# A change to a kernel

A Trainium2 kernel in raw Bass. Each change is traced through the code before it is run; then its result is given, and at the end why.

## The inputs

From the reference program:

~~~python
D_MODEL = 2048
BATCH = 1
SEQ = 256
DEPTH = 1
DEC_BATCH = 8
DEC_SEQ = 8
PAST_LEN = 2048
PAGE_SIZE = 128
HG_HEADS = 8
HG_DK = 128
HG_DV = 128
HG_WIDTH = HG_HEADS * HG_DV
HG_CHUNK = 64
DA_HEADS = 8
DA_DH = 64
DA_DV = 2 * DA_DH
DA_WIDTH = DA_HEADS * DA_DV
N_BUCKETS = 32
REL_MAX_DISTANCE = 128
Q_BLOCK = 128
D_FF = ((8 * D_MODEL // 3 + 255) // 256) * 256
RMS_EPS = 1e-6
NEG_INF = -1e30
_IN_SIZES = (HG_HEADS * HG_DK, HG_HEADS * HG_DK, HG_WIDTH, HG_WIDTH,
             2 * DA_HEADS * DA_DH, 2 * DA_HEADS * DA_DH, DA_WIDTH, D_MODEL, D_MODEL)
IN_SPLIT_POINTS = tuple(int(s) for s in np.cumsum(_IN_SIZES)[:-1])
N_IN = int(sum(_IN_SIZES))
kernel_name = 'hgrn2_diffattn_gated_hybrid_step'
_drawn_inputs = setup_inputs
def setup_inputs(seed: int = 0) -> dict:
    key = jax.random.key(seed)
    ks = jax.random.split(key, 26)
    n_pages = PAST_LEN // PAGE_SIZE
    n_used = DEC_BATCH * n_pages
    n_pool = n_used + max(1, n_used // 4)
    f32 = jnp.float32
    def nrm(k, shape, scale):
        return jax.random.normal(k, shape, f32) * scale
    def gain(k, shape):
        return 1.0 + 0.02 * jax.random.normal(k, shape, f32)
    page_table = jax.random.permutation(ks[5], n_pool)[:n_used].reshape(DEC_BATCH, n_pages).astype(jnp.int32)
    return {
        'x_prompt': nrm(ks[0], (BATCH, SEQ, D_MODEL), 1.0),
        'x_sample': nrm(ks[1], (DEC_BATCH, DEC_SEQ, D_MODEL), 1.0),
        'cache_k': nrm(ks[2], (DEPTH, n_pool, PAGE_SIZE, 2 * DA_HEADS, DA_DH), 1.0),
        'cache_v': nrm(ks[3], (DEPTH, n_pool, PAGE_SIZE, DA_HEADS, DA_DV), 1.0),
        'state_hgrn': nrm(ks[4], (DEPTH, DEC_BATCH, HG_HEADS, HG_DK, HG_DV), 0.5),
        'page_table': page_table,
        'norm_mix_pre': gain(ks[6], (DEPTH, D_MODEL)),
        'norm_mix_post': gain(ks[7], (DEPTH, D_MODEL)),
        'norm_ffn_pre': gain(ks[8], (DEPTH, D_MODEL)),
        'norm_ffn_post': gain(ks[9], (DEPTH, D_MODEL)),
        'w_in': nrm(ks[10], (DEPTH, D_MODEL, N_IN), D_MODEL ** -0.5),
        'hg_lb_logits': nrm(ks[11], (DEPTH + 1, HG_HEADS * HG_DK), 0.1),
        'hg_norm_w': gain(ks[12], (DEPTH, HG_DV)),
        'da_lambda_q1': nrm(ks[13], (DEPTH, DA_DH), 0.1),
        'da_lambda_k1': nrm(ks[14], (DEPTH, DA_DH), 0.1),
        'da_lambda_q2': nrm(ks[15], (DEPTH, DA_DH), 0.1),
        'da_lambda_k2': nrm(ks[16], (DEPTH, DA_DH), 0.1),
        'da_subln_w': gain(ks[17], (DEPTH, DA_DV)),
        'rel_bias_table': nrm(ks[18], (N_BUCKETS, 2 * DA_HEADS), 0.5),
        'w_branch_hg': nrm(ks[19], (DEPTH, HG_WIDTH, D_MODEL), HG_WIDTH ** -0.5),
        'w_branch_da': nrm(ks[20], (DEPTH, DA_WIDTH, D_MODEL), DA_WIDTH ** -0.5),
        'w_out': nrm(ks[21], (DEPTH, D_MODEL, D_MODEL), D_MODEL ** -0.5),
        'w_ffn_up': nrm(ks[22], (DEPTH, D_MODEL, 2 * D_FF), D_MODEL ** -0.5),
        'w_ffn_down': nrm(ks[23], (DEPTH, D_FF, D_MODEL), D_FF ** -0.5),
    }
def setup_inputs(seed=0):
    import zlib
    import numpy as np
    out = dict(_drawn_inputs(seed))
    spreads = {}
    factors = {'norm_mix_post': 3.429,
     'norm_ffn_pre': 3.44,
     'norm_ffn_post': 4.814,
     'hg_norm_w': 6.201,
     'da_subln_w': 4.38}
    for name, (base, spread) in spreads.items():
        noise = np.random.default_rng([zlib.crc32(name.encode()), seed]).standard_normal(out[name].shape)
        drawn = base * np.exp(spread * noise) if base else spread * noise
        out[name] = jnp.asarray(drawn.astype(out[name].dtype))
    for name, factor in factors.items():
        out[name] = (out[name] * factor).astype(out[name].dtype)
    return out
~~~

## The kernel

This version passes the check below. Parts that the changes do not touch are left out, as marked.

~~~python
from contextlib import ExitStack
import concourse.bass as bass
from concourse import mybir
ALU = mybir.AluOpType
ACT = mybir.ActivationFunctionType
AX_X = mybir.AxisListType.X
F32 = mybir.dt.float32
F32R = mybir.dt.float32r
I32 = mybir.dt.int32
P = 128
D_MODEL, D_FF = 2048, 5632
SEQ, NB, NQ = 256, 8, 8
T = SEQ + NB * NQ
HEADS, MAPS, DH, DV = 8, 16, 64, 128
PAGE, PAGES, POOL = 128, 16, 160
PAST = PAGE * PAGES
CHUNK, CHUNKS = 64, T // 64
# ... lines 18 to 20 left out
LAM_INIT = 0.2
# ... lines 22 to 25 left out
BIAS_L = 384
# ... lines 27 to 34 left out
LAST = NB - 1
# ... lines 36 to 39 left out
        self.use, self.ahead = {}, {}
# ... lines 41 to 66 left out
class Steps:
    def __init__(self, sem, names, lead=0):
        self.sem, self.names, self.lead, self.next = sem, names.split(), lead, 0
    def at(self, rnd, name):
        return len(self.names) * (rnd + self.lead) + self.names.index(name) + 1
    def begin(self):
        self.next = 0
    def done(self, ins, name):
        assert self.names[self.next] == name, (self.names[self.next], name)
        self.next += 1
        ins.then_inc(self.sem, 1)
    def last(self, rnd):
        return self.at(rnd, self.names[-1])
def build(nc, xT, ck, cv, st, pt, w_in, w_hg, w_da, w_out, w_up, w_dn, nrm, hgw, lbl, lamv,
          table, c_ident, c_scan, c_causal, c_own, c_pick, c_hot, c_coef,
          y_T, k_T, v_T, h_p, h_s):
    with ExitStack() as ctx:
        def sb(name, shape, dt=F32, where=None):
            return (where or ctx).enter_context(nc.sbuf_tensor(name, shape, dt))
        def sem(name):
            return ctx.enter_context(nc.semaphore(name))
# ... lines 88 to 92 left out
        ident = sb("ident", [P, P])
# ... lines 94 to 96 left out
        hg_w = sb("hg_w", [P, 2])
# ... lines 98 to 100 left out
        cf = sb("cf", [P, 1])
        neg_lam = sb("neg_lam", [P, 1])
        lam_s = sb("lam_s", [P, 8])
        pages = sb("pages", [1, NB * PAGES], I32)
        o_all = sb("o_all", [P, KT, T])
        o_hg, o_da = o_all[:, 0:HEADS, :], o_all[:, HEADS:, :]
        stage = [sb(f"stage{j}", [P, 4, T]) for j in range(2)]
        ps = ctx.enter_context(nc.psum_tensor("ps", [P, 8, 512], F32))
        at_ring = ExitStack()
        raw_all = sb("raw", [P, RING, 1024], F32, at_ring)
        raw = [raw_all[:, j, :] for j in range(RING)]
        at_in = ExitStack()
        x_hi = sb("x_hi", [P, KT, T], F32R, at_in)
        x_lo = sb("x_lo", [P, KT, T], F32R, at_in)
# ... lines 115 to 122 stand in the diff
        at_x = ExitStack()
        x_sq = [sb(f"x_sq{j}", [P, 2, T], F32, at_x) for j in range(3)]
        x_raw = sb("x_raw", [P, KT, T], F32, at_x)
        v_all = sb("v_all", [NB * NQ, HEADS * DV], F32, at_x)
# ... lines 127 to 133 left out
        at_r = ExitStack()
        mq, mk, mv = (sb(n, [P, T], F32, at_r) for n in ("mq", "mk", "mv"))
        s0 = sb("s0", [P, NB, DV], F32, at_r)
# ... lines 137 to 144 left out
        mxk = sb("mxk", [P, 6], F32, at_r)
        l_all = sb("l_all", [P, 2], F32, at_r)
        w_row = sb("w_row", [P, 1], F32, at_r)
        mx = sb("mx", [P, 4], F32, at_r)
# ... lines 149 to 155 stand in the diff
        kin = sb("kin", [P, T], F32, at_h)
        fg = sb("fg", [P, T], F32, at_h)
# ... lines 158 to 175 stand in the diff
        v_new = sb("v_new", [NQ, HEADS * DV], F32, at_mix)
        o_rows = sb("o_rows", [P, 2 * DV], F32, at_mix)
        o_second = sb("o_second", [P, HEADS, NQ], F32, at_mix)
        n_sq = sb("n_sq", [P, T + SEQ], F32, at_mix)
# ... lines 180 to 219 left out
        set_out = sem("set_out")
# ... lines 221 to 223 left out
        const_ready = sem("const_ready")
        x_landed = [sem(f"x_landed{q}") for q in range(8)]
        gain_landed = sem("gain_landed")
# ... lines 227 to 233 stand in the diff
        head_landed = sem("head_landed")
# ... lines 235 to 242 stand in the diff
        page_used = sem("page_used")
        mix_landed = sem("mix_landed")
        v_n_landed = sem("v_n_landed")
        k_pe = Steps(sem("k_pe"), "new s0 s1 s2 s3 ss", 1)
        k_act = Steps(sem("k_act"), "q silu g0 g1 g2 g3 p sq sh rt rt_da", 1)
        k_vec = Steps(sem("k_vec"), "new silu m0 m1 m2 near m3 mx nmx r w sl rs on og rs_da da", 1)
        v_pe = Steps(sem("v_pe"), "pt pn new ot", 1)
        v_act = Steps(sem("v_act"), "p0 pn o ot", 1)
        v_vec = Steps(sem("v_vec"), "p1 o", 1)
        q_zero = sem("q_zero")
        d_pe = Steps(sem("d_pe"), "ss")
        d_act = Steps(sem("d_act"), "h6 hh sq rt dh0 dh1")
        d_vec = Steps(sem("d_vec"), "l6 hl r n dl0 dl1")
        b_act = Steps(sem("b_act"), "e0 e1 e2 e3 hi0 hi1")
        b_vec = Steps(sem("b_vec"), "yh0 yh1 yd0 sum0 lo0 yd1 sum1 lo1")
        gate_landed = [sem(f"gate_landed{b}") for b in range(4)]
        x_back = sem("x_back")
        m_act = Steps(sem("m_act"), "c0 c1 c2 c3 sq")
        m_vec = Steps(sem("m_vec"), "part sum", 1)
        e_pe = Steps(sem("e_pe"), "ss rs")
        l_act = Steps(sem("l_act"), "q0 c0 q1 c1 q2 c2 q3 c3")
        l_vec = Steps(sem("l_vec"), "s0 s1 s2")
        e_act = Steps(sem("e_act"), "rt ha rs h0 h1 sq0 h2 h3 sq1 h4 h5 sq2 h6 h7 sq3 rt2")
        e_vec = Steps(sem("e_vec"), "rs na xa n0 x0 la l0 n1 x1 n2 x2 l1 n3 x3 l2 n4 x4 l3 n5 x5 l4"
                      " t0 n6 x6 l5 n7 x7 l6 t1 l7 t2 t3 sum rs2")
        e_pe2 = Steps(sem("e_pe2"), "ss")
        f_act = Steps(sem("f_act"), "e")
        f_vec = Steps(sem("f_vec"), "g gs u act")
        down_done = sem("down_done")
        g_act = Steps(sem("g_act"), "c0 c1 c2 c3 c4 c5 c6 c7 q0 q1 w")
        g_vec = Steps(sem("g_vec"), "p0 s0 p1 s1")
        t_act = Steps(sem("t_act"), "q0 w0 q1 w1 q2 w2 q3 w3 q4 w4 q5 w5 q6 w6 q7 w7")
        t_vec = Steps(sem("t_vec"), "s0 s1 s2 s3 s4 s5 s6")
        y_pe = Steps(sem("y_pe"), "ss rs p0 p1 p2 p3 p4")
        y_act = Steps(sem("y_act"), "rt y0 y1 y2 y3 y4")
        y_vec = Steps(sem("y_vec"), "rs n0 n1 n2 n3 n4 m5 y5 m6 y6 m7 y7 m8 y8")
# ... lines 279 to 283 left out
        def load(sp, r, slot, src, first=False):
            if not first:
                sp.wait_ge(lo_ready, r - RAW + 1)
            sp.dma_start(raw[slot][:, :], src).then_inc(raw_landed[slot], 16)
        def split_hi(act, r, slot, use, first=False):
# ... lines 289 to 291 left out
            act.activation(w_hi[slot % HALVES][:, :], raw[slot][:, :], ACT.Copy).then_inc(hi_ready, 1)
# ... lines 293 to 297 left out
        def first_hi(act, r, slot, use):
# ... lines 299 to 301 left out
            act.activation(w_hi[slot % HALVES][:, :], raw[slot][:, :], ACT.Copy).then_inc(hi_ready, 1)
# ... lines 303 to 308 left out
        def round_hi(act, r, kind, q):
# ... lines 310 to 312 left out
            act.activation(w_hi[q % HALVES][:, :], raw[ring_of(r).slot[kind, q]][:, :], ACT.Copy).then_inc(hi_ready, 1)
# ... lines 314 to 326 left out
        def products(pe, r, slot, xh, xl, bank, q, nq, free, by_bank=True):
# ... lines 328 to 337 left out
            for m in range(4):
# ... lines 339 to 341 left out
                for c in range(2):
                    first, last = q == 0 and c == 0, q == nq - 1 and c == 1
# ... lines 344 to 367 left out
        def in_products(pe, r, q, free, bank=0):
            products(pe, r, q, lambda c: x_hi[:, 2 * q + c, :], lambda c: x_lo[:, 2 * q + c, :], bank, q, 8, free)
        NT = [(0, P), (P, P), (2 * P, CHUNK)]
        ROOT_AT = [(0, 0), (1, 0), (0, 1)]
        def token_sums(pe, c, src, bank, at, **flags):
            b, col = ROOT_AT[c]
            for j in range(NT[c][1] // 32):
                t0 = NT[c][0] + 32 * j
# ... lines 376 to 404 left out
        def head_loads(pool, h):
            pool.wait_ge(h_pe.sem, h_pe.at(h - 1, "vk"))
            pool.wait_ge(h_vec.sem, h_vec.at(h - 1, "nmax"))
            for dst, tile in ((mq, DQT), (mk, DKT), (mv, DVT)):
                pool.dma_start(dst[:, :], uT[bass.ds(tile + h, 1)].rearrange("a p t -> (a p) t")).then_inc(head_landed, 16)
# ... lines 410 to 413 left out
        def state_load(pool, h):
            pool.wait_ge(h_vec.sem, h_vec.at(h, "nmax"))
            pool.dma_start(s0[:, :, :], st.rearrange("b h p v -> h p b v")[
                bass.ds(h, 1)].rearrange("a p b v -> (a p) b v")).then_inc(s0_landed, 16)
        def read_set(dve, s, to, stored, bank=0):
            dve.wait_ge(stage_free, stored)
            for m in range(4):
                bank_ready(dve, s, m, 8 * s + 8)
                dve.tensor_tensor(stage[to][:, m, :], ps[:, bank + m, 0:T], rs_all[:, :], ALU.mult).then_inc(set_out, 1)
        def hg_set(h):
            return FIRST - 1 + 2 * h
        def gate_set(g):
            return FIRST + 2 * g
        def act_head(act, q, h):
            x = stage[0]
            if q == 1:
                h_act.begin()
                act.wait_ge(set_out, 4 * hg_set(h) + 2)
                act.wait_ge(h_pool.sem, h_pool.last(h - 1))
                h_act.done(act.activation(kin[:, :], x[:, 1, :], ACT.Sigmoid), "ef")
            if q == 2:
                act.wait_ge(h_pe.sem, h_pe.at(h, "vk"))
                h_act.done(act.activation(v_tok[:, :, :], ps[:, 6, 0:2 * P].rearrange("p (c d) -> p c d", c=2),
                                          ACT.Copy), "tok")
                act.wait_ge(h_vec.sem, h_vec.at(h, "kin"))
                h_act.done(act.activation(lg[:, :], fg[:, :], ACT.Ln), "lg")
# ... lines 440 to 446 stand in the diff
                    for b, (c0, c1) in enumerate(((0, P), (P, 3 * P))):
                        k = 2 * m + b
                        ins = act.activation(s_at[:, m, c0:c1], s_at[:, m, c0:c1], ACT.Exp,
                                             bias=nmx[:, k:k + 1], accum_out=sm[:, k:k + 1])
# ... lines 451 to 474 stand in the diff
                dve.wait_ge(h_vec.sem, h_vec.at(h, name))
# ... lines 476 to 481 stand in the diff
                h_vec.done(dve.tensor_scalar(kin[:, :], fg[:, :], -1.0, 1.0, ALU.mult, ALU.add), "kin")
                dve.wait_ge(h_pe.sem, h_pe.at(h, "scores"))
                for m in range(2):
# ... lines 485 to 494 left out
                h_vec.done(dve.tensor_scalar(nmx[:, :], mx[:, :], -1.0, None, ALU.mult), "nmax")
            if q == 2:
                dve.wait_ge(h_act.sem, h_act.at(h, "lg"))
                chain(dve.tensor_tensor_scan(G[:, :], scan_keep[:, :], lg[:, :], 0.0, ALU.mult, ALU.add), "G")
                for t0, k, n in ((0, SEQ // CHUNK, CHUNK), (SEQ, NB, NQ)):
                    g = G[:, t0:t0 + k * n].rearrange("p (k n) -> p k n", n=n)
                    ins = dve.tensor_tensor(lg[:, t0:t0 + k * n].rearrange("p (k n) -> p k n", n=n),
                                            g[:, :, n - 1:n].broadcast_to([P, k, n]), g, ALU.subtract)
                h_vec.done(ins, "Gd")
# ... lines 504 to 511 stand in the diff
                chain(dve.tensor_scalar(rc[:, 2:4], rc[:, 2:4], neg_lam[:, 0:1], None, ALU.mult), "rcl")
                spans = ((0, P), (P, 3 * P))
                for b, (c0, c1) in enumerate(spans):
# ... lines 515 to 520 left out
            def new_state(b, bank):
                for k in range(4 * b, 4 * b + 4):
                    last = SEQ + NQ * k + NQ - 1
                    ins = dve.scalar_tensor_tensor(s0[:, k, :], s0[:, k, :], eG[:, last:last + 1],
# ... lines 525 to 547 stand in the diff
                                           ps[:, 4, 0:T]), "o")
            if q == 10:
                dve.wait_ge(h_pe.sem, h_pe.at(h, "ds_s"))
# ... lines 551 to 563 stand in the diff
                pe.wait_ge(head_landed, HEAD_LOADS * (h + 1))
                pe.wait_ge(v_vec.sem, v_vec.last(h - 1))
                for m in range(2):
                    own_q, own_k = mq[DH * m:DH * m + DH, :], mk[DH * m:DH * m + DH, :]
                    pe.matmul(ps[:, 4 + m, 0:P], own_q[:, 0:P], own_k[:, 0:P], start=True, stop=True)
                    ins = pe.matmul(ps[:, 4 + m, P:3 * P], own_q[:, P:SEQ], own_k[:, 0:SEQ], start=True, stop=True)
                h_pe.done(ins, "scores")
                for j in range(2):
                    ins = pe.transpose(ps[:, 6, j * P:(j + 1) * P], mv[:, j * P:(j + 1) * P], ident[:, :])
# ... lines 573 to 624 stand in the diff
            pool.wait_ge(set_out, 4 * s + 4)
            pool.dma_start(uT[bass.ds(tile, 4)].rearrange("c p t -> p c t"), stage[at][:, :, :]).then_inc(u_stored, 16)
        HEAD_STORES = 16 * 2
        def pool_head(pool, h):
# ... lines 629 to 635 stand in the diff
            if ahead is None:
                return
            back, kind, q = ahead
            rnd = r + back
# ... lines 640 to 647 left out
        def sync_round(sp, r):
            ring, page_of = ring_of(r), {}
            for kind, q in ring.slot:
                slot = ring.slot[kind, q]
                if kind in "KV":
# ... lines 653 to 655 left out
                    src = (ck if kind == "K" else cv)[bass.ds(page, 1)].rearrange("a p n -> (a p) n")
                else:
                    src = (branch_w(0, q) if kind == "D" and isinstance(r, int) and r == LAST
                           else w_granule(w_in, q, gate_set(r) if kind == "A" else hg_set(r + 1)))
                freed(sp, r, ring.ahead[kind, q])
                sp.dma_start(raw[slot][:, :], src).then_inc(raw_landed[slot], 16)
        def act_pages(act, r, what):
            if what == "q":
# ... lines 664 to 666 left out
                for m in range(2):
                    own = slice(DH * m, DH * m + DH)
# ... lines 669 to 682 left out
            elif what == "sq":
                act.wait_ge(h_vec.sem, h_vec.at(r, "o"))
# ... lines 685 to 694 left out
            elif what == "silu":
                act.wait_ge(set_out, 4 * hg_set(r) + 4)
                k_act.done(act.activation(n_e[:, :], stage[0][:, 3, :], ACT.Sigmoid), "silu")
            elif what == "p0":
                act.wait_ge(v_pe.sem, v_pe.at(r, "pt"))
# ... lines 700 to 712 left out
        def vec_pages(dve, r, what):
            def chain(ins, name):
                k_vec.done(ins, name)
                dve.wait_ge(k_vec.sem, k_vec.at(r, name))
# ... lines 717 to 739 left out
                dve.wait_ge(v_pe.sem, v_pe.at(r, "pt"))
# ... lines 741 to 1014 left out
        def act_pair(act, i):
            for k in range(8 if i == 0 else 0, 16):
# ... lines 1017 to 1021 left out
                if i == 0 and k == 8:
                    act_gate_in(act, 0, 0)
                    for b in range(2):
                        act.wait_ge(d_vec.sem, d_vec.at(0, "n"))
                        d_act.done(act.activation(in_halves(br_hi[1][:, half[b], :]), by_parity(o_da[:, half[b], :]), ACT.Copy,
                                                  scale=1.0 - LAM_INIT), f"dh{b}")
# ... lines 1028 to 1033 left out
        def act_samples(act):
# ... lines 1035 to 1039 left out
            d_act.done(act.activation(s_smp.rearrange("p (b t) -> p b t", b=4), ps[:, 0:4, T:T + P], ACT.Sqrt,
                                      scale=1.0 / DV, bias=eps_c[:, 0:1]), "rt")
# ... lines 1042 to 1174 left out
        def pe_last_set(pe):
# ... lines 1176 to 1179 left out
            for m in range(4):
                for q in qs:
                    wh = w_hi[q % HALVES][:, :].rearrange("p (c m k) -> p c m k", c=2, m=4)
                    wl = w_lo[q % HALVES][:, :].rearrange("p (c m k) -> p c m k", c=2, m=4)
                    for c in range(2):
                        k, last = 2 * q + c, q == 7 and c == 1
# ... lines 1186 to 1207 left out
        def act_hidden(act, j, at=0):
# ... lines 1209 to 1223 left out
        def vec_hidden(dve, j, at=0):
# ... lines 1225 to 1242 left out
        def vec_ffn_squares(dve, part):
            def add(a, b, name):
# ... lines 1245 to 1275 left out
        def pe_first_hidden(pe):
# ... lines 1277 to 1287 left out
            for i, (q, part) in enumerate(FIRST_UP):
# ... lines 1289 to 1291 left out
                    pe.wait_ge(e_act.sem, e_act.at(0, "rs"))
# ... lines 1293 to 1299 left out
                if i == GATE_END:
                    pe.wait_ge(e_vec.sem, e_vec.at(0, "sum"))
                    for e in range(2):
                        own = slice(T // 2 * e, T // 2 * e + T // 2)
# ... lines 1304 to 1309 left out
        def down(eng, do, end=None):
            for pas in range(2):
                def one(k, q, i, do):
# ... lines 1313 to 1452 left out
        def vec_rest(dve):
# ... lines 1454 to 1465 left out
            def chain(ins, name, st=e_vec):
                st.done(ins, name)
                dve.wait_ge(st.sem, st.at(0, name))
# ... lines 1469 to 1471 left out
            dve.wait_ge(e_pe.sem, e_pe.at(0, "rs"))
# ... lines 1473 to 1491 left out
            dve.wait_ge(e_act.sem, e_act.at(0, "rs"))
# ... lines 1493 to 1531 left out
            dve.wait_ge(y_pe.sem, y_pe.at(0, "rs"))
# ... lines 1533 to 1543 left out
        def pe_rest(pe):
# ... lines 1545 to 1555 left out
            pe.wait_ge(e_vec.sem, e_vec.at(0, "rs"))
# ... lines 1557 to 1561 left out
            def down_granule(pas, k, r, slot, use, q):
# ... lines 1563 to 1565 left out
                for m in range(8):
# ... lines 1567 to 1571 left out
                    add = dict(start=False, stop=q > 3, skip_group_check=q > 3)
# ... lines 1573 to 1578 left out
            def down_end(pas, k, r, slot, use, q):
# ... lines 1580 to 1582 left out
                for m in range(8):
                    c = slice(P * m, P * m + P)
                    for back in range(MERGED - 1, -1, -1):
                        at = (slot - back) % HALVES
                        xh, xl = paired(hid_hi[at][:, :]), paired(hid_lo[at][:, :])
                        add = dict(start=False, stop=True, skip_group_check=True)
# ... lines 1589 to 1606 left out
            pe.wait_ge(y_vec.sem, y_vec.at(0, "rs"))
            y_pe.done(spread_roots(pe, 0), "rs")
            pe.matmul(ps[:, 3, 0:T], ident[:, :], o_all[:, 3, :], start=True, stop=True)
            for b in range(len(Y_BANKS)):
# ... lines 1611 to 1617 left out
                for g in range(Y_PARTS[b][1] - Y_PARTS[b][0]):
                    ins = pe.matmul(ps[:, Y_BANKS[b] + g, 0:T], ident[:, :], ffn[:, 2 * b + g, :], start=False, stop=True,
                                    skip_group_check=True)
# ... lines 1621 to 1642 left out
        def _(act):
            for steps in (h_act, k_act, v_act):
                act.sem_inc(steps.sem, len(steps.names))
            act.wait_ge(u_vec.sem, u_vec.at(0, "ones"))
            act.activation(lam_s[:, 6:7], eps_c[:, 0:1], ACT.Copy)
            act.wait_ge(gain_landed, 16)
            for q in range(8):
# ... lines 1650 to 1654 left out
                if q > 2:
                    act.wait_ge(u_vec.sem, u_vec.at(0, f"a{q - 2}"))
                u_act.done(act.activation(x_sq[q and 1 + q % 2][:, :, :], x_raw[:, 2 * q:2 * q + 2, :], ACT.Square), f"s{q}")
                if q == 6:
                    act.wait_ge(u_vec.sem, u_vec.at(0, "lb_d"))
                    u_act.done(act.activation(lb_t[:, 3:5, :], lb_t[:, 3:5, :], ACT.Exp), "lb_e")
                    act.wait_ge(u_vec.sem, u_vec.at(0, "lam_d"))
# ... lines 1662 to 1672 left out
            for n in range(SETS_U - 1, FIRST):
# ... lines 1674 to 1676 left out
                act.activation(v_all[:, 512 * v:512 * v + 512], ps[0:NB * NQ, 4 + v, :], ACT.Copy).then_inc(new_v_kept, 1)
# ... lines 1678 to 1685 left out
        def _(dve):
            def chain(ins, name):
                u_vec.done(ins, name)
                dve.wait_ge(u_vec.sem, u_vec.at(0, name))
# ... lines 1690 to 1703 left out
                u_vec.done(dve.tensor_reduce(lam_s[:, 0:2], lam_p[:, :, :], AX_X, ALU.add), "lam_d")
            def lower_bounds_end():
                dve.wait_ge(u_act.sem, u_act.at(0, "lam_e"))
                chain(dve.tensor_tensor(lb_t[:, 5, :], lb_t[:, 3, :], lb_t[:, 4, :], ALU.add), "lb_s")
# ... lines 1708 to 1714 stand in the diff
                chain(dve.scalar_tensor_tensor(cf[:, :], lam_s[:, 5:6], coef[:, 1:2], coef[:, 0:1],
                                               ALU.mult, ALU.add), "cf")
            for q in range(8):
# ... lines 1718 to 1730 left out
            u_vec.done(dve.tensor_copy(bias_vec[:, :], ps[0:MAPS, 6, 0:BIAS_L]), "bias_vec")
            lower_bounds_end()
            for q in range(AHEAD):
# ... lines 1734 to 1739 stand in the diff
                    if q == max(first, 2):
                        read_set(dve, n - 1, at, n, bank)
                    split_lo(dve, 8 * n + q, q)
# ... lines 1743 to 1754 left out
        def _(pe):
            for steps in (h_pe, k_pe, v_pe):
                pe.sem_inc(steps.sem, len(steps.names))
            def plain(n, v=None):
                for q in range(8):
                    in_products(pe, 8 * n + q, q, lambda m: pe.wait_ge(set_out, 4 * n + m - 3))
                    if q == 3 and v is not None:
                        pe.wait_ge(set_out, 4 * n)
# ... lines 1763 to 1765 left out
            pe.wait_ge(u_vec.sem, u_vec.at(0, "ones"))
            keep_going(pe, 13)
            for q in range(8):
                entry_products(pe, q)
                if q == 6:
                    pe.wait_ge(const_landed, CONSTS)
                    pe.wait_ge(u_vec.sem, u_vec.at(0, "tab"))
                    u_pe.done(pe.matmul(ps[0:MAPS, 6, 0:BIAS_L], tab[:, :], hot[:, :], start=True, stop=True), "bias")
            pe.wait_ge(u_vec.sem, u_vec.at(0, "sum"))
            u_pe.done(pe.matmul(ps[:, 7, 0:T], ones[:, :], x_sum[:, :], start=True, stop=True), "ss")
            def second_set_free(m):
                if m == 2:
                    pe.wait_ge(u_vec.sem, u_vec.at(0, "bias_vec"))
# ... lines 1779 to 1782 left out
            for q in range(8):
                in_products(pe, 16 + q, q, lambda m: pe.wait_ge(set_out, m + 1))
# ... lines 1785 to 1794 left out
        def _(pool):
            pool.sem_inc(h_pool.sem, 1)
            pool.sem_inc(stage_free, 2)
# ... lines 1798 to 1804 stand in the diff
                if n == 1:
                    pool.wait_ge(u_vec.sem, u_vec.at(0, "bias_vec"))
                    pool.dma_start(bias_rows, bias_vec[:, :].unsqueeze(1).broadcast_to([MAPS, P, BIAS_L])).then_inc(bias_stored, 16)
                pool.wait_ge(u_stored, 16 * n + 16)
                pool.sem_inc(stage_free, 1)
            for dst, tile in ((q_all, DQT), (k_all, DKT)):
                pool.dma_start(dst[:, :, :], uT[tile:tile + 8].rearrange("c p t -> p c t")[:, :, SEQ:T]).then_inc(mix_landed, 16)
            pool.wait_ge(bias_stored, 16)
            head_loads(pool, 0)
            rows = [[P * BIAS_L, MAPS]]
            pool.dma_start(near[:, :], bass.AP(bias_rows.tensor, P - 1, rows + [[BIAS_L - 1, NQ], [1, NEAR]])).then_inc(mix_landed, 16)
            pool.dma_start(far[:, :], bass.AP(bias_rows.tensor, 0, rows + [[BIAS_L, NQ], [1, 2]])).then_inc(mix_landed, 16)
# ... lines 1817 to 1819 left out
            for dst, tile in ((k_T, DKT), (v_T, DVT)):
                pool.dma_start(dst.rearrange("c p t -> (c p) t"), uT[tile:tile + 8].rearrange("c p t -> (c p) t")).then_inc(copied, 16)
# ... lines 1822 to 1832 left out
def kernel(**inputs):
# ... lines 1834 to 1839 left out
    def blocks(w):
# ... lines 1841 to 1844 left out
    both = [t.reshape(2, HEADS, DH).transpose(1, 0, 2).reshape(-1) for t in (dq, dk)]
    hg = np.stack([t.reshape(HEADS, P) for t in (hq, hf, hi, ho)], 1).reshape(-1)
    gate = np.stack([t.reshape(4, 512) for t in (gh, gd)], 1).reshape(-1)
    turns = np.stack([gate.reshape(NB, 512), np.roll(hg.reshape(HEADS, 512), -1, 0)], 1).reshape(-1)[:-512]
    columns = np.concatenate(both + [dv, hg[:512], turns])
    scan = np.ones((P, T), np.float32)
# ... lines 1851 to 1871 stand in the diff
    arrays = {
        "xT": np.concatenate([a["x_prompt"][0], a["x_sample"].reshape(NB * NQ, D_MODEL)]).T.reshape(KT, P, T),
        "ck": a["cache_k"][0].reshape(POOL, PAGE, 2, HEADS, DH).transpose(0, 2, 4, 3, 1).reshape(POOL, P, HEADS * PAGE),
# ... lines 1875 to 1880 left out
        "hgw": np.stack([a["hg_norm_w"][0], a["da_subln_w"][0]], 1),
        "lbl": np.stack([cols(v) for v in a["hg_lb_logits"]], 1),
        "lamv": np.stack([a[f"da_lambda_{k}"][0] for k in ("q1", "k1", "q2", "k2")])[None],
# ... lines 1884 to 1890 stand in the diff
            "h_s": (NB, HEADS, P, DV)}
    nc = bacc.Bacc("TRN2", target_bir_lowering=False, num_devices=1)
    arrays = {k: np.ascontiguousarray(v) for k, v in arrays.items()}
# ... lines 1894 to 1904 left out
~~~

## The check

Each version is built for the chip and then run in the instruction-level simulator with its race detector on. The run must end, and the outputs must be finite and agree with the reference within bounds. A version can fail by a data race, a semaphore race, a deadlock, NaN or inf, wrong values, a read of memory that it has not written, or a refusal by the build. The simulator fills memory that was never written with NaN and refuses most reads of bytes that still belong to an earlier tile.

## Change 1, to the kernel above

~~~diff
--- before.py
+++ after.py
@@ -115,8 +115,7 @@
         scan_keep = sb("scan_keep", [P, T], F32, at_in)
         rs_all = sb("rs_all", [P, T], F32, at_in)
         causal = sb("causal", [P, T], I32, at_in)
-        own = sb("own", [CHUNK, NB // 2], F32, at_in)
-        pick = sb("pick", [P, 32], F32, at_in)
+        own = sb("own", [P, NB // 2], F32, at_in)
         lb_t = sb("lb_t", [P, 8, HEADS], F32, at_in)
         lb, omlb = lb_t[:, 6, :], lb_t[:, 7, :]
         aT = sb("aT", [P, T], F32, at_in)
@@ -149,7 +148,11 @@
         nmx = sb("nmx", [P, 4], F32, at_r)
         sm = sb("sm", [P, 4], F32, at_r)
         rc = sb("rc", [P, 4], F32, at_r)
-        state = sb("state", [P, 4, DV], F32, at_r)
+        state = sb("state", [P, 2, DV], F32, at_r)
+        s_mid = sb("s_mid", [P, DV], F32, at_r)
+        q_pad = sb("q_pad", [P, 4, 3 * NQ], F32, at_r)
+        i_smp = sb("i_smp", [P, 4, 2, 2 * NQ], F32, at_r)
+        kd_smp = sb("kd_smp", [P, 4, 2, 2 * NQ], F32, at_r)
         s_all = sb("s_all", [P, PAST + NQ], F32, at_r)
         n_e = sb("n_e", [P, T], F32, at_r)
         at_h = ExitStack()
@@ -158,18 +161,21 @@
         lg = fg
         G = sb("G", [P, T], F32, at_h)
         eG = sb("eG", [P, T], F32, at_h)
-        kg = sb("kg", [P, T], F32, at_h)
         kd = fg
-        qg = sb("qg", [P, T], F32, at_h)
+        qg_all = sb("qg_all", [P, T + CHUNK], F32, at_h)
+        qg = qg_all[:, 0:T]
         v_tok = sb("v_tok", [P, 2, P], F32, at_h)
         i_tok = sb("i_tok", [P, 3, DV], F32, at_h)
         kd_tok = sb("kd_tok", [P, 3, P], F32, at_h)
-        o_s0 = sb("o_s0", [P, 2, DV], F32, at_h)
-        i_own = sb("i_own", [CHUNK, NB // 2, DV], F32, at_h)
+        i_own = sb("i_own", [P, NB // 2, DV], F32, at_h)
         s_at = sb("s_at", [P, 2, 3 * P], F32, at_h)
         pd2 = sb("pd2", [P, 3 * P], F32, at_h)
         pd = sb("pd", [P, 3 * P], F32, at_h)
         pdt = pd2.rearrange("p (c k) -> p c k", c=3)
+        e_neg = pd2[:, 0:T]
+        kg = sb("kg", [P, 4 * P], F32, at_h)
+        KG_AT = {0: 0, 1: 128, 2: 192, 3: 320}
+        KG_PAIR, KG_SMP = {1: 64, 3: 256}, 384
         at_h.close()
         at_mix = ExitStack()
         p_keys = sb("p_keys", [P, PAGES, P], F32, at_mix)
@@ -227,7 +233,7 @@
         u_pe = Steps(sem("u_pe"), "bias ss")
         u_act = Steps(sem("u_act"), "h0 s0 h1 s1 h2 s2 h3 s3 h4 s4 h5 s5 h6 s6 lb_e lam_e h7 s7 root")
         u_vec = Steps(sem("u_vec"), "ones tab l0 l1 a1 l2 a2 l3 a3 l4 a4 l5 a5 lb_max lb_d lam_p lam_d l6 a6 l7 a7 sum bias_vec"
-                      " lb_s lb_r lb omlb aT lam1 lam2 neg cf rs")
+                      " lb_s lb_r lb omlb lam1 lam2 neg cf rs")
         copied = sem("copied")
         bias_stored = sem("bias_stored")
         new_v_turned, new_v_kept, new_v_stored = sem("new_v_turned"), sem("new_v_kept"), sem("new_v_stored")
@@ -235,8 +241,8 @@
         HEAD_LOADS = 16 * 5
         s0_landed = sem("s0_landed")
         h_pe = Steps(sem("h_pe"), "scores vk i_t kd_t a ds o_s0 pd_t pv o ds_s", 1)
-        h_act = Steps(sem("h_act"), "ef tok lg eG p i_tok kd_tok pdt o_s0 o_att", 1)
-        h_vec = Steps(sem("h_vec"), "fg kin s max nmax G Gd qkd rc rcl pd2 pd own aT st1 st2 st3 st4 o s_new", 1)
+        h_act = Steps(sem("h_act"), "ef tok lg eG p i_tok kd_tok i_smp pdt o_att", 1)
+        h_vec = Steps(sem("h_vec"), "i_smp fg kin s max nmax G Gd qk qkd rc rcl pd2 pd aT st1 mid st2 own o s_new", 1)
         passed = sem("passed")
         h_pool = Steps(sem("h_pool"), "stored", 1)
         head_stored = sem("head_stored")
@@ -440,7 +446,7 @@
             if q == 3:
                 act.wait_ge(h_vec.sem, h_vec.at(h, "Gd"))
                 act.activation(eG[:, :], G[:, :], ACT.Exp)
-                act.activation(kg[:, :], G[:, :], ACT.Exp, scale=-1.0)
+                act.activation(e_neg, G[:, :], ACT.Exp, scale=-1.0)
                 h_act.done(act.activation(kd[:, :], lg[:, :], ACT.Exp), "eG")
                 act.wait_ge(h_vec.sem, h_vec.at(h, "nmax"))
                 for m in range(2):
@@ -451,24 +457,28 @@
                 h_act.done(ins, "p")
             if q == 4:
                 act.wait_ge(h_pe.sem, h_pe.at(h, "i_t"))
-                h_act.done(by_token(act, i_tok, 6), "i_tok")
+                h_act.done(by_token(act, i_tok, 6, 2), "i_tok")
             if q == 5:
                 act.wait_ge(h_pe.sem, h_pe.at(h, "kd_t"))
-                h_act.done(by_token(act, kd_tok, 4), "kd_tok")
+                h_act.done(by_token(act, kd_tok, 4, 3), "kd_tok")
             if q == 6:
+                act.wait_ge(h_pe.sem, h_pe.at(h, "o_s0"))
+                h_act.done(act.activation(i_tok[:, 2, :], ps[:, 6, 2 * P:3 * P], ACT.Copy), "i_smp")
                 act.wait_ge(h_pe.sem, h_pe.at(h, "pd_t"))
                 h_act.done(act.activation(pdt[:, :, :], ps[:, 5, 0:3 * P].rearrange("p (c d) -> p c d", c=3),
                                           ACT.Copy), "pdt")
-                act.wait_ge(h_vec.sem, h_vec.at(h, "st4"))
-                h_act.done(act.activation(o_s0[:, :, :], ps[:, 6, 2 * DV:4 * DV].rearrange("p (g d) -> p g d", g=2),
-                                          ACT.Copy), "o_s0")
             if q == 7:
                 act.wait_ge(h_pe.sem, h_pe.at(h, "pv"))
                 h_act.done(act.activation(o_da[:, bass.ds(h, 1), 0:SEQ].rearrange("p a t -> p (a t)"),
                                           ps[:, 6, 0:SEQ], ACT.Copy), "o_att")
-        def by_token(act, dst, bank):
-            act.activation(dst[:, 0:2, :], ps[:, bank, 0:2 * P].rearrange("p (c d) -> p c d", c=2), ACT.Copy)
-            return act.activation(dst[0:CHUNK, 2, :], ps[0:CHUNK, bank, 2 * P:3 * P], ACT.Copy)
+        def by_token(act, dst, bank, blocks):
+            return act.activation(dst[:, 0:blocks, :], ps[:, bank, 0:blocks * P].rearrange("p (c d) -> p c d", c=blocks),
+                                  ACT.Copy)
+        kg_smp = kg[:, KG_SMP:].rearrange("p (j s t) -> p j s t", j=4, s=2)
+        def by_chunks(tokens):
+            return tokens[:, 0:SEQ].rearrange("p (b s t) -> p b s t", b=2, s=2)
+        def by_four(tokens):
+            return tokens[:, SEQ:T].rearrange("p (j t) -> p j t", j=4)
         def vec_head(dve, q, h):
             def chain(ins, name):
                 h_vec.done(ins, name)
@@ -476,6 +486,8 @@
             x = stage[0]
             if q == 1:
                 h_vec.begin()
+                dve.wait_ge(set_out, 4 * hg_set(h) + 3)
+                h_vec.done(dve.tensor_copy(i_smp[:, :, 1, :], by_four(x[:, 2, :])), "i_smp")
                 dve.wait_ge(h_act.sem, h_act.at(h, "ef"))
                 chain(dve.tensor_scalar(fg[:, :], kin[:, :], omlb[:, bass.ds(h, 1)], lb[:, bass.ds(h, 1)],
                                         ALU.mult, ALU.add), "fg")
@@ -504,8 +516,22 @@
             if q == 3:
                 dve.wait_ge(h_act.sem, h_act.at(h, "eG"))
                 dve.tensor_tensor(qg[:, :], x[:, 0, :], eG[:, :], ALU.mult)
-                dve.tensor_tensor(kg[:, :], kg[:, :], kin[:, :], ALU.mult)
-                h_vec.done(dve.tensor_tensor(kd[:, :], kd[:, :], kin[:, :], ALU.mult), "qkd")
+                four = kg[:, 0:6 * CHUNK].rearrange("p (b s t) -> p b s t", b=2, s=3)[:, :, 0:3:2, :]
+                dve.tensor_tensor(four, by_chunks(e_neg), by_chunks(kin), ALU.mult)
+                dve.tensor_tensor(kg_smp[:, :, 1, :], by_four(e_neg), by_four(kin), ALU.mult)
+                dve.tensor_tensor(kd_smp[:, :, 1, :], by_four(kd), by_four(kin), ALU.mult)
+                chain(dve.tensor_tensor(kd[:, 0:SEQ], kd[:, 0:SEQ], kin[:, 0:SEQ], ALU.mult), "qk")
+                for c in (0, 2):
+                    own_end, next_end = (eG[:, CHUNK * k + CHUNK - 1:CHUNK * k + CHUNK] for k in (c, c + 1))
+                    at, pair = KG_AT[c], KG_PAIR[c + 1]
+                    dve.tensor_scalar(kg[:, pair:pair + CHUNK], kg[:, at:at + CHUNK], own_end, None, ALU.mult)
+                    now = slice(CHUNK * c, CHUNK * c + CHUNK)
+                    dve.tensor_scalar(kd[:, now], kd[:, now], next_end, None, ALU.mult)
+                dve.tensor_scalar(qg_all[:, T:], qg[:, 3 * CHUNK:SEQ], eG[:, 3 * CHUNK - 1:3 * CHUNK], None, ALU.mult)
+                q_smp = qg[:, SEQ:T].rearrange("p (j g t) -> p j g t", g=2, t=NQ)
+                q_at = q_pad[:, :, :]
+                q_two = bass.AP(q_at.tensor, q_at.offset, [list(q_at.ap[0]), [3 * NQ, 4], [2 * NQ, 2], [1, NQ]])
+                h_vec.done(dve.tensor_copy(q_two, q_smp), "qkd")
             if q == 4:
                 dve.wait_ge(h_act.sem, h_act.at(h, "p"))
                 chain(dve.reciprocal(rc[:, :], sm[:, :]), "rc")
@@ -525,23 +551,20 @@
                                                    ps[:, bank, k % 4 * DV:(k % 4 + 1) * DV], ALU.mult, ALU.add)
                 return ins
             if q == 5:
-                dve.wait_ge(h_act.sem, h_act.at(h, "i_tok"))
-                h_vec.done(dve.tensor_tensor(
-                    i_own[:, :, :], i_tok[0:CHUNK, 2:3, :].broadcast_to([CHUNK, NB // 2, DV]),
-                    own[:, :].unsqueeze(2).broadcast_to([CHUNK, NB // 2, DV]), ALU.mult), "own")
                 dve.wait_ge(h_pe.sem, h_pe.at(h, "a"))
                 dve.sem_inc(passed, 1)
-                dve.copy_predicated(aT[:, 0:SEQ], causal[:, 0:SEQ], ps[:, 5, 0:SEQ])
-                h_vec.done(dve.copy_predicated(aT[0:CHUNK, SEQ:T], causal[0:CHUNK, SEQ:T], ps[0:CHUNK, 5, SEQ:T]), "aT")
+                h_vec.done(dve.copy_predicated(aT[:, :], causal[:, :], ps[:, 5, 0:T]), "aT")
             if q == 6:
-                dve.wait_ge(h_pe.sem, h_pe.at(h, "o_s0"))
+                third, fourth = (eG[:, CHUNK * c + CHUNK - 1:CHUNK * c + CHUNK] for c in (2, 3))
+                dve.wait_ge(h_pe.sem, h_pe.at(h, "ds"))
                 chain(dve.tensor_copy(state[:, 0, :], ps[:, 4, 0:DV]), "st1")
-                for c in range(1, 4):
-                    last = CHUNK * c + CHUNK - 1
-                    at = c // 2 * DV
-                    ins = dve.scalar_tensor_tensor(state[:, c, :], state[:, c - 1, :], eG[:, last:last + 1],
-                                                   ps[:, 4 + 2 * (c % 2), at:at + DV], ALU.mult, ALU.add)
-                    chain(ins, f"st{c + 1}")
+                chain(dve.tensor_scalar(s_mid[:, :], state[:, 0, :], third, None, ALU.mult), "mid")
+                h_vec.done(dve.scalar_tensor_tensor(state[:, 1, :], s_mid[:, :], fourth, ps[:, 4, DV:2 * DV],
+                                                    ALU.mult, ALU.add), "st2")
+                dve.wait_ge(h_act.sem, h_act.at(h, "i_smp"))
+                h_vec.done(dve.tensor_tensor(
+                    i_own[:, :, :], i_tok[:, 2:3, :].broadcast_to([P, NB // 2, DV]),
+                    own[:, :].unsqueeze(2).broadcast_to([P, NB // 2, DV]), ALU.mult), "own")
             if q == 9:
                 dve.wait_ge(h_pe.sem, h_pe.at(h, "o"))
                 h_vec.done(dve.tensor_copy(o_hg[:, bass.ds(h, 1), :].rearrange("p a t -> p (a t)"),
@@ -551,13 +574,12 @@
                 new_state(0, 6)
                 h_vec.done(new_state(1, 5), "s_new")
         def pe_head(pe, q, h):
-            x, seq = stage[0], range(SEQ // CHUNK)
+            x = stage[0]
             span = [slice(CHUNK * c, CHUNK * (c + 1)) for c in range(CHUNKS)]
-            rows = [slice(CHUNK * (c % 2), CHUNK * (c % 2) + CHUNK) for c in seq]
-            def to_tokens(src, bank):
+            def to_tokens(src, samples, bank):
                 pe.sem_inc(passed, 1)
-                for j, (t0, n) in enumerate(NT):
-                    ins = pe.transpose(ps[0:n, bank, j * P:(j + 1) * P], src[:, t0:t0 + n], ident[:, :])
+                for j, tokens in enumerate((src[:, 0:P], src[:, P:SEQ], samples.rearrange("p j s t -> p (j s t)"))):
+                    ins = pe.transpose(ps[:, bank, j * P:(j + 1) * P], tokens, ident[:, :])
                 return ins
             if q == 0:
                 h_pe.begin()
@@ -573,52 +595,50 @@
                 h_pe.done(ins, "vk")
             if q == 1:
                 pe.wait_ge(set_out, 4 * hg_set(h) + 3)
+                pe.wait_ge(h_vec.sem, h_vec.at(h, "i_smp"))
                 pe.wait_ge(h_act.sem, h_act.at(h, "tok"))
-                h_pe.done(to_tokens(x[:, 2, :], 6), "i_t")
+                h_pe.done(to_tokens(x[:, 2, :], i_smp[:, :, :, :], 6), "i_t")
             if q == 3:
                 pe.wait_ge(h_vec.sem, h_vec.at(h, "qkd"))
-                h_pe.done(to_tokens(kd, 4), "kd_t")
-                for t0, n in NT:
-                    ins = pe.matmul(ps[0:n, 5, t0:t0 + n], kg[:, t0:t0 + n], qg[:, t0:t0 + n], start=True, stop=True)
-                h_pe.done(ins, "a")
+                h_pe.done(to_tokens(kd, kd_smp[:, :, :, :], 4), "kd_t")
+                for c in (0, 2):
+                    pe.matmul(ps[0:CHUNK, 5, span[c]], kg[:, KG_AT[c]:KG_AT[c] + CHUNK], qg[:, span[c]], start=True, stop=True)
+                for c in (1, 3):
+                    pe.matmul(ps[:, 5, span[c]], kg[:, KG_PAIR[c]:KG_PAIR[c] + P], qg[:, span[c]], start=True, stop=True)
+                h_pe.done(pe.matmul(ps[:, 5, SEQ:T], kg[:, KG_SMP:KG_SMP + P], qg[:, SEQ:T], start=True, stop=True), "a")
             if q == 4:
                 pe.wait_ge(h_act.sem, h_act.at(h, "kd_tok"))
-                for c in seq:
-                    at = c // 2 * DV
-                    ins = pe.matmul(ps[:, 4 + 2 * (c % 2), at:at + DV], kd_tok[rows[c], c // 2, :],
-                                    i_tok[rows[c], c // 2, :], start=True, stop=True)
+                for k in range(2):
+                    ins = pe.matmul(ps[:, 4, k * DV:(k + 1) * DV], kd_tok[:, k, :], i_tok[:, k, :], start=True, stop=True)
                 h_pe.done(ins, "ds")
                 pe.wait_ge(s0_landed, 16 * h + 16)
-                for b in range(NB):
-                    g, j = b // 4, b % 4
-                    t0, at = SEQ + 32 * g, (2 + g) * DV
-                    ins = pe.matmul(ps[32 * j:32 * j + 32, 6, at:at + DV], qg[:, t0:t0 + 32], s0[:, b, :],
-                                    start=True, stop=True)
+                for g in range(2):
+                    for j in range(4):
+                        ins = pe.matmul(ps[32 * j:32 * j + 16, 6, 2 * P:3 * P], q_pad[:, j, NQ * g:NQ * g + 16],
+                                        s0[:, 2 * j + g, :], start=g == 0, stop=g == 1)
                 h_pe.done(ins, "o_s0")
                 pe.wait_ge(h_vec.sem, h_vec.at(h, "aT"))
                 for j in range(3):
                     ins = pe.transpose(ps[:, 5, j * P:(j + 1) * P], pd[:, j * P:(j + 1) * P], ident[:, :])
                 h_pe.done(ins, "pd_t")
             if q == 5:
-                pe.wait_ge(h_act.sem, h_act.at(h, "o_s0"))
+                pe.wait_ge(h_act.sem, h_act.at(h, "pdt"))
                 pe.matmul(ps[:, 6, 0:P], v_tok[:, 0, :], pdt[:, 0, :], start=True, stop=True)
                 pe.matmul(ps[:, 6, P:2 * P], v_tok[:, 0, :], pdt[:, 1, :], start=True, stop=False)
                 h_pe.done(pe.matmul(ps[:, 6, P:2 * P], v_tok[:, 1, :], pdt[:, 2, :], start=False, stop=True), "pv")
             if q == 6:
-                for j, (t0, n) in enumerate(NT):
-                    pe.matmul(ps[:, 4, t0:t0 + n], i_tok[0:n, j, :], aT[0:n, t0:t0 + n], start=True, stop=True)
-                    for c in ((1,), (2, 3), ())[j]:
-                        pe.matmul(ps[:, 4, span[c]], state[:, c - 1, :], qg[:, span[c]], start=False, stop=True,
-                                  skip_group_check=True)
-                for g in range(2):
-                    t0 = SEQ + 32 * g
-                    ins = pe.matmul(ps[:, 4, t0:t0 + 32], o_s0[:, g, :], pick[:, :], start=False, stop=True,
-                                    skip_group_check=True)
-                h_pe.done(ins, "o")
+                pe.wait_ge(h_vec.sem, h_vec.at(h, "st2"))
+                pe.matmul(ps[:, 4, 0:P], i_tok[:, 0, :], aT[:, 0:P], start=True, stop=True)
+                pe.matmul(ps[:, 4, P:SEQ], i_tok[:, 1, :], aT[:, P:SEQ], start=True, stop=False)
+                third = qg_all[:, 2 * CHUNK:3 * CHUNK]
+                later = bass.AP(third.tensor, third.offset, [list(third.ap[0]), [T - 2 * CHUNK, 2], [1, CHUNK]])
+                pe.matmul(ps[:, 4, P:SEQ], state[:, 0, :], later, start=False, stop=True)
+                h_pe.done(pe.matmul(ps[:, 4, SEQ:T], i_tok[:, 2, :], aT[:, SEQ:T], start=True, stop=True), "o")
             if q == 7:
                 pe.wait_ge(h_act.sem, h_act.at(h, "o_att"))
+                pe.wait_ge(h_vec.sem, h_vec.at(h, "own"))
                 for b in range(2):
-                    t = slice(32 * b, 32 * b + 32)
+                    t = slice(CHUNK * b, CHUNK * b + CHUNK)
                     ins = pe.matmul(ps[:, 6 - b, :], kd_tok[t, 2, :], i_own[t, :, :], start=True, stop=True)
                 h_pe.done(ins, "ds_s")
         def store_set(pool, s, at, tile):
@@ -629,7 +649,7 @@
             one = bass.ds(h, 1)
             pool.wait_ge(h_vec.sem, h_vec.at(h, "s_new"))
             pool.sem_inc(passed, 1)
-            pool.dma_start(h_p[one].rearrange("a p v -> (a p) v"), state[:, 3, :]).then_inc(head_stored, 16)
+            pool.dma_start(h_p[one].rearrange("a p v -> (a p) v"), state[:, 1, :]).then_inc(head_stored, 16)
             pool.dma_start(h_s.rearrange("b h p v -> h p b v")[one].rearrange("a p b v -> (a p) b v"),
                            s0[:, :, :]).then_inc(head_stored, 16)
         def freed(eng, r, ahead):
@@ -1708,7 +1728,6 @@
                 chain(dve.reciprocal(lb_t[:, 5, :], lb_t[:, 5, :]), "lb_r")
                 chain(dve.tensor_tensor(lb, lb_t[:, 3, :], lb_t[:, 5, :], ALU.mult), "lb")
                 u_vec.done(dve.tensor_scalar(omlb, lb, -1.0, 1.0, ALU.mult, ALU.add), "omlb")
-                u_vec.done(dve.memset(aT[:, :], 0.0), "aT")
                 chain(dve.tensor_tensor(lam_s[:, 4:5], lam_s[:, 2:3], lam_s[:, 3:4], ALU.subtract), "lam1")
                 chain(dve.tensor_scalar(lam_s[:, 5:6], lam_s[:, 4:5], LAM_INIT, None, ALU.add), "lam2")
                 u_vec.done(dve.tensor_scalar(neg_lam[:, :], lam_s[:, 5:6], -1.0, None, ALU.mult), "neg")
@@ -1734,6 +1753,8 @@
                 split_lo(dve, 8 + q, q)
             dve.wait_ge(u_act.sem, u_act.at(0, "root"))
             chain(dve.reciprocal(rs_all[:, :], rs_all[:, :]), "rs")
+            for padded in (q_pad[:, :, :], i_smp[:, :, 0, :], kd_smp[:, :, 0, :], kg_smp[:, :, 0, :]):
+                dve.memset(padded, 0.0)
             dve.memset(q_rows[:, :, :], 0.0).then_inc(q_zero, 1)
             def set_lo(n, at, first=0, bank=0):
                 for q in range(first, 8):
@@ -1798,7 +1819,7 @@
             pool.wait_ge(x_landed[2], 16)
             for dst, src in ((lb_t[:, 0:2, :], lbl), (lam_in[:], lamv.broadcast_to([P, 4, DH])), (coef[:], c_coef),
                              (ident[:], c_ident), (hot[:], c_hot), (tab[0:32, :], table), (scan_keep[:], c_scan),
-                             (causal[:], c_causal), (own[:], c_own), (pick[:], c_pick), (hg_w[:], hgw), (pages[:], pt)):
+                             (causal[:], c_causal), (own[:], c_own), (aT[:], c_pick), (hg_w[:], hgw), (pages[:], pt)):
                 pool.dma_start(dst, src).then_inc(const_landed, 16)
             for n in range(SETS_U):
                 store_set(pool, n, n % 2, 4 * n)
@@ -1851,21 +1872,21 @@
     scan[:, 0:SEQ:CHUNK] = 0
     scan[:, SEQ::NQ] = 0
     i = np.arange(CHUNK)
-    tri = (i[:, None] <= i[None, :]).astype(np.int32)
-    same = (i[:, None] // NQ == i[None, :] // NQ).astype(np.int32)
+    row = np.arange(P)
+    token = row // 32 * 16 + row % 32 - 16
     causal = np.zeros((P, T), np.int32)
-    for c in range(SEQ // CHUNK):
-        t0 = c % 2 * CHUNK
-        causal[t0:t0 + CHUNK, CHUNK * c:CHUNK * c + CHUNK] = tri
-    causal[0:CHUNK, SEQ:T] = tri * same
+    for t0 in range(0, SEQ, P):
+        causal[:, t0:t0 + P] = row[:, None] <= row[None, :]
+    causal[:, SEQ:T] = ((row % 32 >= 16)[:, None] & (token[:, None] // NQ == i[None, :] // NQ)
+                        & (token[:, None] <= i[None, :]))
     hot = np.zeros((33, BIAS_L), np.float32)
     for j in range(BIAS_L):
         dist = 255 - j
         hot[32 if dist < 0 else bucket(dist), j] = 1
-    pick = np.zeros((P, 32), np.float32)
-    for b in range(4):
-        for t in range(NQ):
-            pick[32 * b + NQ * b + t, NQ * b + t] = 1
+    pick = np.zeros((P, T), np.float32)
+    for t in range(CHUNK):
+        pick[t // 16 * 32 + t % 16, SEQ + t] = 1
+    own = (row % 32 >= 16)[:, None] & (row[:, None] // 32 % 2 * 2 + row[:, None] % 16 // NQ == np.arange(NB // 2)[None, :])
     coef = np.zeros((P, 2), np.float32)
     second = np.arange(P) // NQ % 2 == 1
     coef[~second, 0], coef[second, 1] = 1, -1
@@ -1884,7 +1905,7 @@
         "table": a["rel_bias_table"].reshape(32, 2, HEADS).transpose(0, 2, 1).reshape(32, MAPS),
         "c_ident": np.eye(P, dtype=np.float32), "c_scan": scan,
         "c_causal": causal,
-        "c_own": (i[:, None] // NQ % 4 == np.arange(NB // 2)[None, :]).astype(np.float32),
+        "c_own": own.astype(np.float32),
         "c_pick": pick, "c_hot": hot, "c_coef": coef,
     }
     outs = {"y_T": (KT, P, T), "k_T": (HEADS, P, T), "v_T": (HEADS, DV, T), "h_p": (HEADS, P, DV),
~~~

### Trace

1. Inventory, in diff order.
- `own` grows from 64 to 128 partitions and `pick` goes.
- `state` shrinks to 2 blocks. `s_mid`, `q_pad`, `i_smp` and `kd_smp` join `at_r`.
- In `at_h`: `qg_all` is T+64 wide, `o_s0` goes, `i_own` has 128 partitions, `e_neg` aliases `pd2`, and `kg` becomes 512 wide and moves last.
- `u_vec` loses "aT". The h_act and h_vec name lists change.
- act: `e_neg`, `by_token` with block counts, and a new copy of bank 6 columns 256:384.
- vec: a copy into `i_smp`, pair scaling, one predicated copy of bank 5, a two-step state, and `own` later.
- pe: padded transposes, pair products, M=16 products into bank 6, and output products in bank 4.
- pool stores `state[:, 1, :]`. The aT memset becomes the `c_pick` load. Four pads are zeroed once.
- Host tables `causal`, `pick` and `own` are rebuilt.

2. Do the Steps lists match issue order?
- DVE: q1 i_smp, fg, kin...; q3 qk, qkd; q4 rc, rcl, pd2, pd; q5 aT; q6 st1, mid, st2, own; then o, s_new. This matches.
- Act: i_tok q4, kd_tok q5, then i_smp, pdt in q6, and o_att. This matches.
- PE names are unchanged: ds, o_s0, pd_t in q4.
- u_vec goes from omlb to lam1 with the memset gone, consistent with the string.

3. Space. Old `at_h` is 6·1280+1024+1536+1536+1024+2048+3072+1536+1536 = 20992 bytes. The new one is 4·1280+1536+1024+1536+1536+2048+3072+1536+1536+2048 = 20992. `at_r` changes by −1024+512+384+512+512 = +896, and `pick` frees 128. The total cannot be formed from the printed lines and the growth is small.

4. Prompt key layout. `four` picks s=0,2 of 64-wide slots with b stride 192, giving 0, 128, 192, 320, which equals KG_AT. For c=0 the scaled copy goes to 64:128, so `kg[:, 64:192]` is scaled chunk 0 followed by chunk 1. For c=2 it goes to 256:320, followed by 320:384. The factor is eG at column 63 or 191, the end of the earlier chunk, so the product is exp(Gend−Gk)·exp(Gq). That is right. These reads of kg and kd follow `chain(..., "qk")`, a completion wait on the last of the preceding DVE writes, so the read-after-write is covered.

5. State. kd of chunks 0 and 2 is multiplied by the next chunk's end, and the sum over 128 rows gives the pair's contribution. state0 is the state after chunk 1, and state1 = state0·third·fourth + ds1. `mid` is chained before `st2` reads it. `later` starts at column 128 with step 320−128=192, so its second run starts at 320=T, where `qg_all[:, T:]` holds chunk 3 times the end of chunk 2. Output columns 128:256 therefore receive both parts. Its start=True product sets the bits and the second accumulates. The next start=True, on SEQ:T, comes after that group ends.

6. Bank 5 and the predicated copy. Chunks 0 and 2 write rows 0:64 only, yet `ps[:, 5, 0:T]` is read on all rows. Is the rest unwritten? "scores" wrote bank 5 columns 0:384 on 128 partitions earlier in the head, so it holds finite data, and `row <= row` masks rows 64:128 for those columns. aT there keeps the zeros of `c_pick`. `const_landed` still counts twelve loads. DVE's own wait on the constants is in left-out lines, where it already needs `own` and `causal`.

7. Sample layout. `i_smp` transposed puts token 16j+t at row 32j+16+t and zeros at 32j..32j+15. `q_two` writes columns 0:8 and 16:24 of each 24. Window g=0 is (q, 0) and window g=1 is (0, q), so rows 0:8 meet `s0[:, 2j]` and rows 8:16 meet `s0[:, 2j+1]`. Tokens 16j+8g+t are sample 2j+g, so this agrees. The output is partitions 32j..32j+15, a legal column tile.

8. Does start=True at g=0 destroy the transposed tokens in rows 16:32? The Trainium skill, in its PSUM page, says first_mm clears bits and not data, and inactive partitions of the quadrant keep their data. Rows 16:32 survive, and g=1 accumulates on the bits set by g=0. Columns 0:256 were already copied, since PE waits for "kd_tok", which follows "i_tok" on act.

9. The combined product. `i_tok[:, 2]` holds o_s0 at 32j+t' and tokens at 32j+16+t'. pick[t//16*32 + t%16, SEQ+t]=1 selects the former. For row 48, token = 16+16−16 = 16, which matches. For row 127, token = 48+31−16 = 63. `causal` leaves rows below 16 of each quadrant untouched, so the picks persist through all heads.

10. `kg` sits in `at_h`, closed before `at_mix`. Could page buffers overwrite `kg_smp[:, :, 0]` after its single memset? Printed `at_mix` ends at 8192+4096+1024+256+2304=15872, while kg_smp starts at 20480; further buffers are left out. If overwritten, their values would only reach A rows with row%32<16, which the mask discards, but the simulator could still refuse the read of `kg` as bytes of another tile. The other pads (`q_pad`, `i_smp`, `kd_smp`) are in `at_r`.

11. Those pads overlay `at_x` at start. x_sq takes 7680, x_raw reaches 28160, v_all reaches 32256. The DVE memset follows act's "root", behind all squares and hi copies, so act is finished with x_raw. Whether q_pad could lie under v_all depends on left-out lines 137–144, which would need about 18 KiB.

12. Sample state. `own` maps row 32j+16+8g+t to (j%2)*2+g, and slices 0:64 and 64:128 feed banks 6 and 5, matching new_state(0,6) and (1,5). Rows of the o_s0 half are multiplied by zero in i_own and meet zero in kd_tok.

13. Bank conflicts.
- Bank 6: o_s0, then act's copy; PE writes pv only after "pdt", which follows "i_smp".
- Bank 4: ds, DVE st1/st2, then o after `wait st2`.
- Bank 5: a, aT, pd_t after aT, pdt, then ds_s after o_att.
No pair is left unordered.

14. Could the new wait close a cycle? DVE q6 waits for act "i_smp", act waits for "o_s0", and PE issues o_s0 before its aT wait. Formerly act q6 waited for DVE st4 at this same q6, and none of the printed `act_head` waits ahead of act q6 needs later DVE work. PE q7 waits for own. No cycle.

15. e_neg reuses the bytes of pdt of h−1, whose reader pv was awaited by act's o_att. Within a head, pd2 is written by DVE after its own reads of e_neg. i_smp is rewritten after i_t of h−1, far behind s_new. state is protected as before by the pool store wait.

16. Weighing. No fault follows from the printed lines. The riskiest new access is act's read of bank 6 columns 256:384, mixing kept transposes with M=16 products. It is closed by `act.wait_ge(h_pe.sem, h_pe.at(h, "o_s0"))` and by first_mm leaving data alone. What remains is hidden layout under the once-zeroed pads and total space. The forecast is a pass.

Verdict before the run: it passes the check (chance of passing: 80 in 100).

### Result

The version passed the check. It also gave the right result on a Trainium2 chip.

## Why change 1 passed

A near version failed with a data race:

~~~text
PsumBankConflict: PSUM bank conflict (core 0): PE WRITE(ps) and the earlier Activation READ(ps) both use PSUM bank 6, partitions 0-31, and nothing orders them: the earlier instruction is Activation instruction #113 and engine PE is only synchronized with Activation instructions through #112.
Prior Instruction I-2150 : ACT Activation wait:S[h_pe]>=R[Activation_tmp_2147] out=[dt.float32@i_tok_set+256:[[384, 128], [1, 128]]] in=[dt.float32@ps_set+3328:[[4096, 128], [1, 128]], 0, 1, 0] func=ActivationFunctionType.Copy  update:S[h_act]++1
[cut]
~~~

From that version to this one:

~~~diff
--- before.py
+++ after.py
@@ -242,5 +242,5 @@
         s0_landed = sem("s0_landed")
         h_pe = Steps(sem("h_pe"), "scores vk i_t kd_t a ds o_s0 pd_t pv o ds_s", 1)
-        h_act = Steps(sem("h_act"), "ef tok lg eG p i_tok kd_tok pdt i_smp o_att", 1)
+        h_act = Steps(sem("h_act"), "ef tok lg eG p i_tok kd_tok i_smp pdt o_att", 1)
         h_vec = Steps(sem("h_vec"), "i_smp fg kin s max nmax G Gd qk qkd rc rcl pd2 pd aT st1 mid st2 own o s_new", 1)
         passed = sem("passed")
@@ -463,9 +463,9 @@
                 h_act.done(by_token(act, kd_tok, 4, 3), "kd_tok")
             if q == 6:
+                act.wait_ge(h_pe.sem, h_pe.at(h, "o_s0"))
+                h_act.done(act.activation(i_tok[:, 2, :], ps[:, 6, 2 * P:3 * P], ACT.Copy), "i_smp")
                 act.wait_ge(h_pe.sem, h_pe.at(h, "pd_t"))
                 h_act.done(act.activation(pdt[:, :, :], ps[:, 5, 0:3 * P].rearrange("p (c d) -> p c d", c=3),
                                           ACT.Copy), "pdt")
-                act.wait_ge(h_pe.sem, h_pe.at(h, "o_s0"))
-                h_act.done(act.activation(i_tok[:, 2, :], ps[:, 6, 2 * P:3 * P], ACT.Copy), "i_smp")
             if q == 7:
                 act.wait_ge(h_pe.sem, h_pe.at(h, "pv"))
@@ -629,5 +629,4 @@
             if q == 6:
                 pe.wait_ge(h_vec.sem, h_vec.at(h, "st2"))
-                pe.wait_ge(h_act.sem, h_act.at(h, "i_smp"))
                 pe.matmul(ps[:, 4, 0:P], i_tok[:, 0, :], aT[:, 0:P], start=True, stop=True)
                 pe.matmul(ps[:, 4, P:SEQ], i_tok[:, 1, :], aT[:, P:SEQ], start=True, stop=False)
~~~

The easiest place to break is PSUM bank 6. Act copies `ps[:, 6, 2 * P:3 * P]` into `i_tok[:, 2, :]`, and PE then writes `pv` into columns 0:256 of the same bank. The columns are disjoint, but the PSUM page puts the conflict at bank × quadrant, so an order is needed.

The only printed `h_act` wait between the `o_s0` products and those PE writes is `pe.wait_ge(h_act.sem, h_act.at(h, "pdt"))`. It covers the copy only because the names run `kd_tok i_smp pdt`, with the copy issued first, so the count for "pdt" includes the "i_smp" increment. The same wait also covers PE's later read of `i_tok[:, 2, :]`.

The near version issued the copy after `pdt`. Its message fits: an Activation copy reading `ps_set+3328` (6·512+256) into `i_tok_set+256`, with PE synchronized only through the Activation instruction just before #113. Its wait for "i_smp" stood at q 6, after `pv` at q 5. The PE instruction is not printed; `pv` is the likely one. Moving the copy ahead orders both uses and makes the q 6 wait unnecessary.

The mixed contents of bank 6 hold because, by the PSUM page, `first_mm` clears bits and not data, so rows 16:32 of each quadrant keep the transposed tokens.

The trace in hindsight. The forecast was right. Step 13 decided it: "PE writes pv only after "pdt", which follows "i_smp"", the very order whose absence made the near version fail. Step 16 ranked the same act read riskiest but named the "o_s0" wait and the kept data, which guard the copy's input, not the later PE write.

The sums 20992, +896, 15872, 20480, 7680, 28160 and 32256 recount as stated.

Steps 3, 6, 10 and 11 leaned in part on left-out lines: total space, DVE's wait for the constants, further `at_mix` buffers, and where `q_pad` falls relative to `v_all`. The pass settles that the space suffices and that no fault arises in the simulator from the other three.

To carry over. When a change adds a PSUM read to one engine's step list, find the next access, read or write, by another engine to that bank and quadrant, whatever its columns, and check that the count it waits for is reached only after the new read.
